# Tree-masked attention: joint K/Q transpose tile with a single evacuation, V staged and spread by groups of eight heads, normalisation and stores moved earlier

A Trainium2 kernel in Tile, reviewed for correctness before it was run.

## The reference

~~~python
import numpy as np
def setup_inputs():
    batch, heads, seq, dim = 8, 12, 512, 64
    depth = int(np.log2(seq))
    return {
        "Q": np.random.randn(batch, heads, seq, dim).astype(np.float32),
        "K": np.random.randn(batch, heads, seq, dim).astype(np.float32),
        "V": np.random.randn(batch, heads, seq, dim).astype(np.float32),
    }
def reference(Q: np.ndarray, K: np.ndarray, V: np.ndarray) -> np.ndarray:
    batch, heads, seq, dim = Q.shape
    scale = 1.0 / np.sqrt(dim)
    mask = np.zeros((seq, seq))
    for i in range(seq):
        mask[i, i] = 1
        parent = i
        while parent > 0:
            parent = (parent - 1) // 2
            mask[i, parent] = 1
    scores = np.einsum('bhqd,bhkd->bhqk', Q, K) * scale
    scores = scores + (1 - mask) * (-1e9)
    weights = np.exp(scores - np.max(scores, axis=-1, keepdims=True))
    weights = weights / (np.sum(weights, axis=-1, keepdims=True) + 1e-10)
    return np.einsum('bhqk,bhkd->bhqd', weights, V).astype(np.float32)
import numpy as _np_drawn
_drawn = setup_inputs
def setup_inputs():
    _np_drawn.random.seed(105976188)
    return _drawn()
~~~

## The kernel before

This version passed the check below.

~~~python
from contextlib import ExitStack
import numpy as np
import ml_dtypes
import concourse.bass as bass
import concourse.tile as tile
from concourse import bass_utils, mybir
from concourse._compat import with_exitstack
CODE = 2048.0
UNITS = (
    ("A", 0), ("B", 0), ("L", 3), ("L", 1), ("A", 3), ("B", 3),
    ("T", 0), ("T", 3), ("T", 2), ("T", 1),
    ("A", 2), ("B", 2), ("L", 0), ("L", 2), ("A", 1), ("B", 1),
)
ROWS = {"T": 0, "L": 32, "A": 64, "B": 96}
TOP = 6
TILE2 = (0, 12, 10, 2)
SELF = (2, 3, 2, 3)
def _psum_unit(u):
    return 9 * (u % 2) + u // 2
def _slot_layout(t):
    found = sorted((_psum_unit(u), ROWS[kind]) for u, (kind, s) in enumerate(UNITS) if s == t)
    return [r for _, r in found], [u for u, _ in found]
def _nodes(u0):
    return np.concatenate(
        [4 * (ROWS[kind] + np.arange(32)) + t for kind, t in UNITS[u0:u0 + 4]]
    )
def _path(n):
    return [1.0 if c == "1" else -1.0 for c in bin(n + 1)[3:]]
def _mask_codes():
    k1 = np.zeros((64, 128), np.float32)
    q1 = np.zeros((64, 4, 128), np.float32)
    k2 = np.zeros((64, 128), np.float32)
    q2 = np.zeros((64, 4, 96), np.float32)
    def key(codes, row, bits, col, node):
        path = _path(node)
        assert len(path) <= bits
        codes[row:row + len(path), col] = np.array(path) * CODE
        codes[row + bits, col] = -len(path) * CODE
    def query(codes, row, bits, col, node):
        path = _path(node)[:bits]
        codes[(slice(row, row + len(path)),) + col] = path
        codes[(row + bits,) + col] = 1.0
    for c, node in enumerate(_nodes(TOP)):
        key(k1, 0, 7, c, node)
    for t in range(4):
        for c, node in enumerate(_nodes(TILE2[t])):
            key(k2, 10 * t, 9, c, node)
        for p in range(128):
            node = 4 * p + t
            query(q1, 0, 7, (t, p), node)
            if p >= 32:
                query(q2, 10 * (SELF[t] if p < 64 else t), 9, (t, p - 32), node)
    both = np.concatenate([k1, q1.reshape(64, -1), k2, q2.reshape(64, -1)], axis=1)
    return np.concatenate([both, both], axis=0)
def _permutations():
    eye = np.eye(128, dtype=np.float32)
    out = [eye]
    for t in range(4):
        out += [eye[:, r:r + 32] for r in _slot_layout(t)[0]]
    return np.concatenate(out, axis=1)
@with_exitstack
def kernel_body(
    ctx: ExitStack,
    tc: tile.TileContext,
    Q: bass.AP,
    K: bass.AP,
    V: bass.AP,
    out: bass.AP,
):
    nc = tc.nc
    B, H, S, D = Q.shape
    P = nc.NUM_PARTITIONS
    assert S == 512 and D == 64 and P == 128 and (B * H) % 4 == 0
    scale = float(1.0 / np.sqrt(D))
    NQ = B * H // 4
    NP = 2 * NQ
    fp32 = mybir.dt.float32
    bf16 = mybir.dt.bfloat16
    AF = mybir.ActivationFunctionType
    ALU = mybir.AluOpType
    Qr = Q.rearrange("b h (p t) d -> p (b h) (t d)", t=4)
    Kr = K.rearrange("b h (p t) d -> p (b h) (t d)", t=4)
    Vr = V.rearrange("b h (p t) d -> p (b h) (t d)", t=4)
    Or = out.rearrange("b h (p t) d -> p (b h) (t d)", t=4)
    const_np = np.concatenate([_permutations(), _mask_codes()], axis=1)
    const_dram = nc.inline_tensor(const_np.astype(ml_dtypes.bfloat16), name="tree_consts")
    ctx.enter_context(tc.manual_schedule())
    consts = ctx.enter_context(tc.tile_pool(name="consts", bufs=1))
    loads = ctx.enter_context(tc.tile_pool(name="loads", bufs=8))
    work = ctx.enter_context(tc.tile_pool(name="work", bufs=4))
    etpool = ctx.enter_context(tc.tile_pool(name="etpool", bufs=3))
    small = ctx.enter_context(tc.tile_pool(name="small", bufs=4))
    opool = ctx.enter_context(tc.tile_pool(name="opool", bufs=9))
    psS = ctx.enter_context(tc.tile_pool(name="psS", bufs=1, space=bass.MemoryType.PSUM))
    psT = ctx.enter_context(tc.tile_pool(name="psT", bufs=1, space=bass.MemoryType.PSUM))
    psO = ctx.enter_context(tc.tile_pool(name="psO", bufs=1, space=bass.MemoryType.PSUM))
    ctile = consts.tile([P, const_np.shape[1]], bf16)
    nc.sync.dma_start(out=ctile[:, :], in_=const_dram.ap())
    ident = ctile[:, 0:128]
    perms = [ctile[:, 128 + 128 * t:256 + 128 * t] for t in range(4)]
    k1code = ctile[:, 640:768]
    q1code = ctile[:, 768:1280]
    k2code = ctile[:, 1280:1408]
    q2code = ctile[:, 1408:1792]
    warm = small.tile([P, 1], fp32, name="warm")
    nc.vector.memset(warm[:, :], 0.0)
    nc.scalar.activation(out=warm[:, :], in_=warm[:, :], func=AF.Exp, scale=scale)
    NV = 3
    NE = 3
    vts, e2s = [], []
    for n in range(NE):
        e2_n = consts.tile([P, 2, 4, 128], bf16, name=f"e2_{n}")
        nc.vector.memset(e2_n[:, :, :, 0:32], 0.0)
        e2s.append(e2_n)
    for n in range(NV):
        vt_n = consts.tile([P, 4, 5, D + 2], bf16, name=f"vt{n}")
        nc.vector.memset(vt_n[:, :, :, D:D + 1], 1.0)
        vts.append(vt_n)
    qsts, ksts, vsts = {}, {}, {}
    qTs, kTs, qps, kps, obs, ets, ofs = {}, {}, {}, {}, {}, {}, {}
    def load_one(name, kept, src, q, parts=1):
        st = loads.tile([P, 4, 4, D], bf16, name=name)
        n = 4 // parts
        for j in range(parts):
            nc.gpsimd.dma_start(
                out=st[:, n * j:n * j + n, :, :].rearrange("p h t d -> p h (t d)"),
                in_=src[:, 4 * q + n * j:4 * q + n * j + n, :],
            )
        kept[q] = st
    def load(q, parts=1):
        load_one("kst", ksts, Kr, q, parts)
        load_one("qst", qsts, Qr, q, parts)
        load_one("vst", vsts, Vr, q)
    def spread_top(q):
        vt, vst = vts[q % NV], vsts[q]
        for j in range(4):
            nc.gpsimd.tensor_copy(
                out=vt[32 * j:32 * j + 32, :, 0, 0:D], in_=vst[0:32, :, UNITS[TOP + j][1], :]
            )
    def spread_leaves(q):
        vt, vst = vts[q % NV], vsts[q]
        for r in range(2):
            p = 64 if r else 0
            nc.vector.tensor_copy(
                out=vt[p:p + 64, :, 1 + r:4 + r:2, 0:D], in_=vst[64:128, :, r:3 + r:2, :]
            )
    def spread_l7(q):
        vt, vst = vts[q % NV], vsts[q]
        def copy(quad, tiles, slots):
            nc.vector.tensor_copy(
                out=vt[32 * quad:32 * quad + 32, :, tiles, 0:D], in_=vst[32:64, :, slots, :]
            )
        copy(0, slice(2, 5, 2), slice(0, 4, 3))
        copy(1, slice(2, 3), slice(2, 3))
        copy(1, slice(4, 5), slice(1, 2))
        copy(2, slice(1, 2), slice(3, 4))
        copy(2, slice(3, 4), slice(0, 1))
        copy(3, slice(1, 4, 2), slice(1, 3))
    def transpose_k(i):
        kp = psT.tile([P, 32, 32], bf16, name="kp")
        kps[i] = kp
        for t in range(4):
            u = _slot_layout(t)[1]
            step = u[1] - u[0]
            for a in range(2):
                if u[2] - u[1] == step:
                    dst = kp[64 * a:64 * a + 64, u[0]:u[3] + 1:step, :]
                else:
                    dst = kp[64 * a:64 * a + 64, u[0]:u[0] + 2 * (u[2] - u[0]), :].rearrange(
                        "p (x y) c -> p x y c", x=2
                    )[:, :, 0:2, :]
                nc.tensor.transpose(
                    out=dst,
                    in_=ksts[i // 2][:, 2 * (i % 2) + a, t, :],
                    identity=perms[t],
                )
    def evac_k(i):
        kT = work.tile([P, 16, 32], bf16, name="kT")
        kTs[i] = kT
        src = kps[i][:, 0:18, :]
        src = bass.AP(
            src.tensor, src.offset, [list(src.ap[0]), [32, 8], [9 * 32, 2], [1, 32]]
        )
        nc.vector.tensor_copy(
            out=kT[:, :, :].rearrange("p (x y) c -> p x y c", y=2), in_=src
        )
    def transpose_q(i):
        qp = psT.tile([P, 4, 128], bf16, name="qp")
        qps[i] = qp
        for t in range(4):
            for a in range(2):
                nc.tensor.transpose(
                    out=qp[64 * a:64 * a + 64, t, :],
                    in_=qsts[i // 2][:, 2 * (i % 2) + a, t, :],
                    identity=ident,
                )
    def evac_q(i):
        qT = work.tile([P, 4, 128], bf16, name="qT")
        qTs[i] = qT
        nc.vector.tensor_copy(out=qT[:, :, :], in_=qps[i][:, :, :])
    def keys(i, a, u):
        return kTs[i][64 * a:64 * a + 64, u:u + 4, :].rearrange("p u c -> p (u c)")
    def scores1(i):
        sp = psS.tile([P, 2, 512], fp32, name="s1")
        for a in range(2):
            nc.tensor.matmul(
                out=sp[:, a, :], lhsT=k1code[64 * a:64 * a + 64, :],
                rhs=q1code[64 * a:64 * a + 64, :], start=True, stop=False,
            )
        for a in range(2):
            nc.tensor.matmul(
                out=sp[:, a, :], lhsT=keys(i, a, TOP),
                rhs=qTs[i][64 * a:64 * a + 64, :, :].rearrange("p t c -> p (t c)"),
                start=False, stop=True,
            )
        et = etpool.tile([P, 2, 4, 128], bf16, name="e1")
        nc.scalar.activation(
            out=et[:, :, :, :].rearrange("p a t c -> p (a t c)"),
            in_=sp[:, :, :].rearrange("p a c -> p (a c)"),
            func=AF.Exp, scale=scale,
        )
        ets[i] = et
    def scores2(i):
        sp = psS.tile([P, 2, 4, 128], fp32, name="s2")
        for a in range(2):
            nc.tensor.matmul(
                out=sp[:, a, :, 32:128], lhsT=k2code[64 * a:64 * a + 64, :],
                rhs=q2code[64 * a:64 * a + 64, :].rearrange("p (t c) -> p t c", t=4),
                start=True, stop=False,
            )
        steps = ((2, 2, 32, 128), (0, 2, 32, 64), (3, 3, 32, 128), (1, 3, 32, 64),
                 (0, 0, 64, 128), (1, 1, 64, 128))
        for t, tile2, lo, hi in steps:
            for a in range(2):
                nc.tensor.matmul(
                    out=sp[:, a, t, lo:hi], lhsT=keys(i, a, TILE2[tile2]),
                    rhs=qTs[i][64 * a:64 * a + 64, t, lo:hi],
                    start=False, stop=(t, tile2) == (1, 1),
                )
        nc.scalar.activation(
            out=e2s[i % NE][:, :, :, 32:128].rearrange("p a t c -> p (a t) c"),
            in_=sp[:, :, :, 32:128].rearrange("p a t c -> p (a t) c"),
            func=AF.Exp, scale=scale,
        )
    def values(i, a):
        hh = 2 * (i % 2) + a
        if a == 0:
            obs[i] = psO.tile([P, 2, 512], fp32, name="ob")
        ob, e1, e2, vt = obs[i], ets[i], e2s[i % NE], vts[(i // 2) % NV]
        def o(t, lo=0, hi=128):
            return ob[lo:hi, a, 65 * t:65 * t + 65]
        for t in range(4):
            nc.tensor.matmul(
                out=o(t), lhsT=e1[:, a, t, :], rhs=vt[:, hh, 0, 0:D + 1],
                start=t == 0, stop=False,
            )
        for t in (2, 3):
            nc.tensor.matmul(
                out=o(t), lhsT=e2[:, a, t, :], rhs=vt[:, hh, 1 + t, 0:D + 1],
                start=False, stop=False,
            )
        for t in (0, 1):
            for lo, tile2 in ((0, SELF[t]), (64, t)):
                nc.tensor.matmul(
                    out=o(t, lo, lo + 64), lhsT=e2[:, a, t, lo:lo + 64],
                    rhs=vt[:, hh, 1 + tile2, 0:D + 1],
                    start=False, stop=t == 1,
                )
    def norm(i):
        q, r = divmod(i, 2)
        if r == 0:
            ofs[q] = opool.tile([P, 4, 4, D], fp32, name="of")
        o4 = obs[i][:, :, 0:260].rearrange("p a (t c) -> p a t c", c=D + 1)
        rec = small.tile([P, 2, 4, 1], fp32, name="rec")
        nc.vector.reciprocal(out=rec[:, :, :, :], in_=o4[:, :, :, D:D + 1])
        nc.vector.tensor_tensor(
            out=ofs[q][:, 2 * r:2 * r + 2, :, :],
            in0=o4[:, :, :, 0:D],
            in1=rec[:, :, :, :].to_broadcast([P, 2, 4, D]),
            op=ALU.mult,
        )
    def store(eng, q, h0=0, n=4):
        eng.dma_start(
            out=Or[:, 4 * q + h0:4 * q + h0 + n, :],
            in_=ofs[q][:, h0:h0 + n, :, :].rearrange("p h t d -> p h (t d)"),
        )
    AHEAD = 6
    BEHIND = 6
    load(0, 2)
    load(1)
    load(2)
    for i in range(2):
        transpose_k(i)
        transpose_q(i)
        evac_k(i)
        evac_q(i)
    spread_top(0)
    spread_leaves(0)
    spread_l7(0)
    loaded, stored = 3, 0
    for i in range(NP + 2):
        q, r = divmod(i, 2)
        if 2 <= i:
            norm(i - 2)
        if i < NP:
            scores1(i)
        if 1 <= i <= NP:
            values(i - 1, 0)
        if i < NP:
            scores2(i)
        if 1 <= i <= NP:
            values(i - 1, 1)
        if i + 2 < NP:
            transpose_k(i + 2)
            transpose_q(i + 2)
            evac_k(i + 2)
            evac_q(i + 2)
        if q + 1 < NQ:
            if r == 0:
                spread_l7(q + 1)
                spread_top(q + 1)
            else:
                spread_leaves(q + 1)
        if loaded < min(NQ, q + 1 + AHEAD):
            load(loaded)
            loaded += 1
        behind = BEHIND if loaded < NQ else 0
        if stored < NQ - 1 and 2 * (stored + behind) + 4 <= i and (r == 1 or loaded == NQ):
            store(nc.gpsimd, stored)
            stored += 1
        if i == NP:
            store(nc.sync, NQ - 1, 0, 2)
    assert loaded == NQ and stored == NQ - 1
    store(nc.sync, NQ - 1, 2, 1)
    store(nc.scalar, NQ - 1, 3, 1)
_INS = ['Q', 'K', 'V']
_OUTS = [((8, 12, 512, 64), 'float32')]
def kernel(**inputs):
    import numpy as _np
    import concourse.bacc as _bacc
    import concourse.tile as _tile
    from concourse import mybir as _mybir
    from concourse.bass_utils import run_bass_kernel_spmd as _run
    nc = _bacc.Bacc("TRN2", target_bir_lowering=False, num_devices=1)
    arrays, args = {}, []
    for name in _INS:
        a = _np.ascontiguousarray(inputs[name])
        if a.dtype.kind in "iu":
            a = a.astype(_np.int64)
        arrays[f"in_{name}_dram"] = a
        args.append(nc.dram_tensor(f"in_{name}_dram", a.shape, _mybir.dt.from_np(a.dtype), kind="ExternalInput").ap())
    for i, (shape, dtype) in enumerate(_OUTS):
        dt = _mybir.dt.from_np(_np.dtype(dtype))
        args.append(nc.dram_tensor(f"out_{i}_dram", shape, dt, kind="ExternalOutput").ap())
    with _tile.TileContext(nc) as tc:
        kernel_body(tc, *args)
    r = _run(nc, [arrays], core_ids=[0])
    got = tuple(r.results[0][f"out_{i}_dram"] for i in range(len(_OUTS)))
    return got[0]
~~~

## The change

The change cuts the number of VectorE and GpSimd instructions per head pair. K and Q are transposed into one two-bank PSUM tile, using a column permutation for Q that matches K's interleaved layout, and a single copy evacuates both. V is staged and rearranged by groups of eight heads, with each level-7 spread expressed as one strided copy per quadrant. Normalisation follows directly after the value matmuls of the same pair, so the pipeline ends one iteration sooner.

~~~diff
--- before.py
+++ after.py
@@ -53,9 +53,9 @@
     both = np.concatenate([k1, q1.reshape(64, -1), k2, q2.reshape(64, -1)], axis=1)
     return np.concatenate([both, both], axis=0)
 def _permutations():
     eye = np.eye(128, dtype=np.float32)
-    out = [eye]
+    out = [eye[:, r:r + 32] for r in (0, 64, 32, 96)]
     for t in range(4):
         out += [eye[:, r:r + 32] for r in _slot_layout(t)[0]]
     return np.concatenate(out, axis=1)
 @with_exitstack
@@ -86,8 +86,9 @@
     const_dram = nc.inline_tensor(const_np.astype(ml_dtypes.bfloat16), name="tree_consts")
     ctx.enter_context(tc.manual_schedule())
     consts = ctx.enter_context(tc.tile_pool(name="consts", bufs=1))
     loads = ctx.enter_context(tc.tile_pool(name="loads", bufs=8))
+    vloads = ctx.enter_context(tc.tile_pool(name="vloads", bufs=5))
     work = ctx.enter_context(tc.tile_pool(name="work", bufs=4))
     etpool = ctx.enter_context(tc.tile_pool(name="etpool", bufs=3))
     small = ctx.enter_context(tc.tile_pool(name="small", bufs=4))
     opool = ctx.enter_context(tc.tile_pool(name="opool", bufs=9))
@@ -95,9 +96,9 @@
     psT = ctx.enter_context(tc.tile_pool(name="psT", bufs=1, space=bass.MemoryType.PSUM))
     psO = ctx.enter_context(tc.tile_pool(name="psO", bufs=1, space=bass.MemoryType.PSUM))
     ctile = consts.tile([P, const_np.shape[1]], bf16)
     nc.sync.dma_start(out=ctile[:, :], in_=const_dram.ap())
-    ident = ctile[:, 0:128]
+    qperm = ctile[:, 0:128]
     perms = [ctile[:, 128 + 128 * t:256 + 128 * t] for t in range(4)]
     k1code = ctile[:, 640:768]
     q1code = ctile[:, 768:1280]
     k2code = ctile[:, 1280:1408]
@@ -112,13 +113,13 @@
         e2_n = consts.tile([P, 2, 4, 128], bf16, name=f"e2_{n}")
         nc.vector.memset(e2_n[:, :, :, 0:32], 0.0)
         e2s.append(e2_n)
     for n in range(NV):
-        vt_n = consts.tile([P, 4, 5, D + 2], bf16, name=f"vt{n}")
+        vt_n = consts.tile([P, 8, 5, D + 2], bf16, name=f"vt{n}")
         nc.vector.memset(vt_n[:, :, :, D:D + 1], 1.0)
         vts.append(vt_n)
     qsts, ksts, vsts = {}, {}, {}
-    qTs, kTs, qps, kps, obs, ets, ofs = {}, {}, {}, {}, {}, {}, {}
+    qTs, kTs, kqps, obs, ets, ofs = {}, {}, {}, {}, {}, {}
     def load_one(name, kept, src, q, parts=1):
         st = loads.tile([P, 4, 4, D], bf16, name=name)
         n = 4 // parts
         for j in range(parts):
@@ -126,79 +127,77 @@
                 out=st[:, n * j:n * j + n, :, :].rearrange("p h t d -> p h (t d)"),
                 in_=src[:, 4 * q + n * j:4 * q + n * j + n, :],
             )
         kept[q] = st
+    def load_v(q):
+        o, half = divmod(q, 2)
+        if half == 0:
+            vsts[o] = vloads.tile([P, 8, 4, D], bf16, name="vst")
+        nc.gpsimd.dma_start(
+            out=vsts[o][:, 4 * half:4 * half + 4, :, :].rearrange("p h t d -> p h (t d)"),
+            in_=Vr[:, 4 * q:4 * q + 4, :],
+        )
     def load(q, parts=1):
         load_one("kst", ksts, Kr, q, parts)
         load_one("qst", qsts, Qr, q, parts)
-        load_one("vst", vsts, Vr, q)
-    def spread_top(q):
-        vt, vst = vts[q % NV], vsts[q]
+        load_v(q)
+    def spread_top(o, h0=0, h1=8):
         for j in range(4):
             nc.gpsimd.tensor_copy(
-                out=vt[32 * j:32 * j + 32, :, 0, 0:D], in_=vst[0:32, :, UNITS[TOP + j][1], :]
-            )
-    def spread_leaves(q):
-        vt, vst = vts[q % NV], vsts[q]
-        for r in range(2):
-            p = 64 if r else 0
-            nc.vector.tensor_copy(
-                out=vt[p:p + 64, :, 1 + r:4 + r:2, 0:D], in_=vst[64:128, :, r:3 + r:2, :]
-            )
-    def spread_l7(q):
-        vt, vst = vts[q % NV], vsts[q]
-        def copy(quad, tiles, slots):
-            nc.vector.tensor_copy(
-                out=vt[32 * quad:32 * quad + 32, :, tiles, 0:D], in_=vst[32:64, :, slots, :]
-            )
-        copy(0, slice(2, 5, 2), slice(0, 4, 3))
-        copy(1, slice(2, 3), slice(2, 3))
-        copy(1, slice(4, 5), slice(1, 2))
-        copy(2, slice(1, 2), slice(3, 4))
-        copy(2, slice(3, 4), slice(0, 1))
-        copy(3, slice(1, 4, 2), slice(1, 3))
-    def transpose_k(i):
-        kp = psT.tile([P, 32, 32], bf16, name="kp")
-        kps[i] = kp
-        for t in range(4):
-            u = _slot_layout(t)[1]
-            step = u[1] - u[0]
-            for a in range(2):
-                if u[2] - u[1] == step:
-                    dst = kp[64 * a:64 * a + 64, u[0]:u[3] + 1:step, :]
-                else:
-                    dst = kp[64 * a:64 * a + 64, u[0]:u[0] + 2 * (u[2] - u[0]), :].rearrange(
-                        "p (x y) c -> p x y c", x=2
-                    )[:, :, 0:2, :]
-                nc.tensor.transpose(
-                    out=dst,
-                    in_=ksts[i // 2][:, 2 * (i % 2) + a, t, :],
-                    identity=perms[t],
-                )
-    def evac_k(i):
-        kT = work.tile([P, 16, 32], bf16, name="kT")
-        kTs[i] = kT
-        src = kps[i][:, 0:18, :]
+                out=vts[o % NV][32 * j:32 * j + 32, h0:h1, 0, 0:D],
+                in_=vsts[o][0:32, h0:h1, UNITS[TOP + j][1], :],
+            )
+    def spread_leaves(o, r, h0=0, h1=8):
+        p = 64 if r else 0
+        nc.vector.tensor_copy(
+            out=vts[o % NV][p:p + 64, h0:h1, 1 + r:4 + r:2, 0:D],
+            in_=vsts[o][64:128, h0:h1, r:3 + r:2, :],
+        )
+    def spread_l7(o, quad, h0=0, h1=8):
+        first, slot, step = ((2, 0, 3), (2, 2, -1), (1, 3, -3), (1, 1, 1))[quad]
+        src = vsts[o][32:64, h0:h1, slot, :]
         src = bass.AP(
-            src.tensor, src.offset, [list(src.ap[0]), [32, 8], [9 * 32, 2], [1, 32]]
+            src.tensor, src.offset, [list(src.ap[0]), list(src.ap[1]), [step * D, 2], [1, D]]
         )
         nc.vector.tensor_copy(
-            out=kT[:, :, :].rearrange("p (x y) c -> p x y c", y=2), in_=src
-        )
-    def transpose_q(i):
-        qp = psT.tile([P, 4, 128], bf16, name="qp")
-        qps[i] = qp
+            out=vts[o % NV][32 * quad:32 * quad + 32, h0:h1, first:first + 3:2, 0:D], in_=src
+        )
+    def transpose_one(dst, i, a, t, units, st, perm):
+        step = units[1] - units[0]
+        if units[2] - units[1] == step:
+            dst = dst[64 * a:64 * a + 64, units[0]:units[3] + 1:step, :]
+        else:
+            gap = units[2] - units[0]
+            dst = dst[64 * a:64 * a + 64, units[0]:units[0] + 2 * gap, :].rearrange(
+                "p (x y) c -> p x y c", x=2
+            )[:, :, 0:2, :]
+        nc.tensor.transpose(
+            out=dst, in_=st[i // 2][:, 2 * (i % 2) + a, t, :], identity=perm
+        )
+    def transpose(i):
+        kqp = psT.tile([P, 2, 32, 32], bf16, name="kqp")
+        kqps[i] = kqp
         for t in range(4):
             for a in range(2):
-                nc.tensor.transpose(
-                    out=qp[64 * a:64 * a + 64, t, :],
-                    in_=qsts[i // 2][:, 2 * (i % 2) + a, t, :],
-                    identity=ident,
+                transpose_one(kqp[:, 0, :, :], i, a, t, _slot_layout(t)[1], ksts, perms[t])
+        for t in range(4):
+            for a in range(2):
+                transpose_one(
+                    kqp[:, 1, :, :], i, a, t, [2 * t, 2 * t + 1, 2 * t + 9, 2 * t + 10],
+                    qsts, qperm,
                 )
-    def evac_q(i):
-        qT = work.tile([P, 4, 128], bf16, name="qT")
-        qTs[i] = qT
-        nc.vector.tensor_copy(out=qT[:, :, :], in_=qps[i][:, :, :])
+    def evac(i):
+        kq = work.tile([P, 2, 16, 32], bf16, name="kq")
+        kTs[i] = kq[:, 0, :, :]
+        qTs[i] = kq[:, 1, :, :].rearrange("p (t u) c -> p t (u c)", t=4)
+        src = kqps[i][:, :, 0:18, :]
+        src = bass.AP(
+            src.tensor, src.offset,
+            [list(src.ap[0]), [1024, 2], [32, 8], [9 * 32, 2], [1, 32]],
+        )
+        nc.vector.tensor_copy(
+            out=kq[:, :, :, :].rearrange("p k (x y) c -> p k x y c", y=2), in_=src
+        )
     def keys(i, a, u):
         return kTs[i][64 * a:64 * a + 64, u:u + 4, :].rearrange("p u c -> p (u c)")
     def scores1(i):
         sp = psS.tile([P, 2, 512], fp32, name="s1")
@@ -242,12 +241,12 @@
             in_=sp[:, :, :, 32:128].rearrange("p a t c -> p (a t) c"),
             func=AF.Exp, scale=scale,
         )
     def values(i, a):
-        hh = 2 * (i % 2) + a
+        hh = 2 * (i % 4) + a
         if a == 0:
             obs[i] = psO.tile([P, 2, 512], fp32, name="ob")
-        ob, e1, e2, vt = obs[i], ets[i], e2s[i % NE], vts[(i // 2) % NV]
+        ob, e1, e2, vt = obs[i], ets[i], e2s[i % NE], vts[(i // 4) % NV]
         def o(t, lo=0, hi=128):
             return ob[lo:hi, a, 65 * t:65 * t + 65]
         for t in range(4):
             nc.tensor.matmul(
@@ -287,49 +286,52 @@
     AHEAD = 6
     BEHIND = 6
     load(0, 2)
     load(1)
+    spread_top(0, 0, 4)
     load(2)
+    spread_top(0, 4, 8)
+    load(3)
     for i in range(2):
-        transpose_k(i)
-        transpose_q(i)
-        evac_k(i)
-        evac_q(i)
-    spread_top(0)
-    spread_leaves(0)
-    spread_l7(0)
-    loaded, stored = 3, 0
-    for i in range(NP + 2):
+        transpose(i)
+        evac(i)
+    for h in (0, 4):
+        for r in range(2):
+            spread_leaves(0, r, h, h + 4)
+        for j in range(4):
+            spread_l7(0, j, h, h + 4)
+    loaded, stored = 4, 0
+    for i in range(NP + 1):
         q, r = divmod(i, 2)
-        if 2 <= i:
-            norm(i - 2)
         if i < NP:
             scores1(i)
         if 1 <= i <= NP:
             values(i - 1, 0)
         if i < NP:
             scores2(i)
         if 1 <= i <= NP:
             values(i - 1, 1)
+            norm(i - 1)
         if i + 2 < NP:
-            transpose_k(i + 2)
-            transpose_q(i + 2)
-            evac_k(i + 2)
-            evac_q(i + 2)
-        if q + 1 < NQ:
-            if r == 0:
-                spread_l7(q + 1)
-                spread_top(q + 1)
+            transpose(i + 2)
+            evac(i + 2)
+        o = i // 4 + 1
+        if o < NQ // 2:
+            if i % 4 == 0:
+                spread_top(o)
+            if i % 4 < 2:
+                spread_l7(o, 2 * (i % 4))
+                spread_l7(o, 2 * (i % 4) + 1)
             else:
-                spread_leaves(q + 1)
+                spread_leaves(o, i % 4 - 2)
         if loaded < min(NQ, q + 1 + AHEAD):
             load(loaded)
             loaded += 1
         behind = BEHIND if loaded < NQ else 0
-        if stored < NQ - 1 and 2 * (stored + behind) + 4 <= i and (r == 1 or loaded == NQ):
+        if stored < NQ - 1 and 2 * (stored + behind) + 3 <= i and (r == 1 or loaded == NQ):
             store(nc.gpsimd, stored)
             stored += 1
-        if i == NP:
+        if i == NP - 1:
             store(nc.sync, NQ - 1, 0, 2)
     assert loaded == NQ and stored == NQ - 1
     store(nc.sync, NQ - 1, 2, 1)
     store(nc.scalar, NQ - 1, 3, 1)
~~~

## The check

The check is the build for the chip, then a run in the instruction-level simulator with its race detector on. The run must end, and the outputs must be finite and agree with the reference within bounds. The ways it can end:

A. it passes
B. a data race: two accesses to the same memory (SBUF, PSUM or DRAM) that nothing orders, a PSUM bank conflict among them
C. a semaphore race: a wait that different increments can meet, or an increment or clear that is not ordered with a wait and can change what the wait sees
D. deadlock or hang: instructions wait on each other for ever, whether the build finds the cycle, the simulator stops, or the run times out
E. NaN or inf turns up in an output or on the way
F. wrong values: finite, but they differ from the reference by more than the check allows
G. a read of memory that was never written or still holds another tile's data, or an access out of bounds
H. the build refuses the kernel: no space, an operand or instruction that the hardware rules do not allow, or a check of the builder such as low-precision accumulation
I. the chip stops the program with an error

## The review, before the run

**PSUM space.** `s1`, `s2` and `ob` take two banks each. `kqp` is [P, 2, 32, 32] bf16, 4096 bytes, so two banks. The total is eight, as before. Plane 0 and plane 1 each fill one bank, and the furthest transpose view ends at unit 24 of 32, so no transpose crosses a bank.

**Q permutation.** The units are `[2 * t, 2 * t + 1, 2 * t + 9, 2 * t + 10]`, with step 1 and then 8, so the `else` branch runs with `gap` 9.
- The column blocks of `qperm` are rows 0, 64, 32, 96.
- The evacuation reads unit 2x+y at PSUM index x+9y. Units 4t to 4t+3 therefore come from 2t, 2t+9, 2t+1, 2t+10, which hold rows 0, 32, 64, 96. The order is natural, as `qTs` needs.
- The four values of t cover 0..7 and 9..16 once each. The unwritten units 8 and 17 are never read.
- Runs are 32 bf16 on 64-byte boundaries. That satisfies the PSUM page of the Trainium skill on paired 2-byte transpose writes.

**`kqp` and `kq` reuse.** `transpose(i + 2)` waits for `evac(i + 1)`, which is earlier in the DVE stream. `kq` has four buffers and about three are live. All waits point backwards in program order, so no cycle appears.

**`ob`.** `norm(i - 1)` now follows `values(i - 1, 1)`, before the next iteration writes `ob`. One buffer is enough.

**V staging.** Octet o is spread in iterations 4(o-1) to 4o-1 and first used by `values(4 * o, 0)` in iteration 4o+1.
- Quads 2 and 3 are loaded before the loop, so octet 1 is ready at i=0. Later octets are also loaded in time.
- Quad 10 opens octet 5 at i=8 and takes octet 0's slot, whose spreads ended before the loop.
- The second half-tile DMA follows the first on the same GpSimd queue, so it inherits the reuse wait.
- `vts[o % NV]` overwrites octet o-3, last read in iteration 4o-8.
- Head index `2 * (i % 4) + a` and tile `(i // 4) % NV` agree with the loads.

**`spread_l7`.** The table gives tiles (2,4) from slots (0,3), (2,4) from (2,1), (1,3) from (3,0), and (1,3) from (1,2). These equal the six old copies. Together with the leaves they fill slots 1–4 on all partitions, and `spread_top` fills slot 0.

**Load and store counts.** Loading starts at 4 and reaches 24 at i=34.
- Stores run on odd i from 15 to 33 (ten), then once per iteration from 34 to 45 (twelve), then at 47. That gives 23, so the assertion holds.
- Quad s is complete at iteration 2s+2 and its store needs i ≥ 2s+3.
- At i=47 `norm(46)` precedes the sync store of heads 0–1. Heads 2 and 3 leave after `norm(47)`.
- `of` reaches nine tiles at i=17 with nine buffers. The tenth, at i=19, reuses tile 0, whose store was issued at i=15.

**SBUF.** The additions are a few KiB, well inside the budget. Numerics are unchanged.

**Least trusted.** Two hand-built access patterns are new in form.
- `evac` reads four free dims, `[1024, 2], [32, 8], [9 * 32, 2], [1, 32]`. The SBUF page of the Trainium skill describes a 4-D operand layout with the partition count held separately, so this fits exactly if `tensor_copy` has the full layout.
- `spread_l7` uses negative steps of -64 and -192 elements. The addresses stay inside the tile: slot 3 goes back to 0, and slot 2 to 1. The same page reports backwards VectorE reads working. Even a tracker that kept only a rough range would still overlap the DMA's half-tile write.

Chances: A 0.81, B 0.03, C 0.01, D 0.02, E 0.01, F 0.03, G 0.02, H 0.06, I 0.01.

Forecast: A

## The result

The version passed the check. It also gave the right result on a Trainium2 chip.

## An earlier try

An earlier version of this change read memory that it had not written, or went out of bounds:

~~~text
RuntimeError: Attempt to read data for sbuf tensor vst_121 (id: 21) accessed memory that's partially uninitialized
~~~

From that version to this one:

~~~diff
--- before.py
+++ after.py
@@ -287,18 +287,20 @@
     BEHIND = 6
     load(0, 2)
     load(1)
+    spread_top(0, 0, 4)
     load(2)
+    spread_top(0, 4, 8)
+    load(3)
     for i in range(2):
         transpose(i)
         evac(i)
-    spread_top(0)
     for h in (0, 4):
         for r in range(2):
             spread_leaves(0, r, h, h + 4)
         for j in range(4):
             spread_l7(0, j, h, h + 4)
-    loaded, stored = 3, 0
-    for i in range(NP + 2):
+    loaded, stored = 4, 0
+    for i in range(NP + 1):
         q, r = divmod(i, 2)
         if i < NP:
             scores1(i)
~~~

## Which parts matter

Each of these was run through the same check:

- the change without its part at lines 57 to 57 (from `out = [eye]`) of the kernel before: gave wrong values ("output 0 (8, 12, 512, 64): relative error 6.565e-01 (under 2e-2 is asked for); farthest at (3, 3, 371, 48): 1.5026435852050781 for -1.8638914823532104")

## Why

**V staging decides the case.** An octet's `vst` is filled by two DMAs, one per quad, and every in-loop spread reads all eight heads. Such a spread is therefore safe only when both loads stand before it in the code.

The earlier try had `loaded, stored = 3, 0` and only `load(0, 2)`, `load(1)` and `load(2)` before the loop. At i=0, `o = i // 4 + 1` is 1, so `spread_top(o)` and two `spread_l7` calls read octet 1, which is quads 2 and 3. `load(loaded)` for quad 3 stood later in the same trip, so heads 4–7 were unwritten. The simulator answered "accessed memory that's partially uninitialized" on a `vst` tile.

The tool text does not name the octet, but the count leaves only octet 1:
- Octet 0 had both quads before the loop.
- Octet 2 is first read at i=4. In that try its quads 4 and 5 were loaded at i=1 and i=2.

This version adds `load(3)` before the loop. Quads 4, 5, 6 and 7 then load at i=0 to 3, and quad k from 8 on loads at i=2(k-6). Octet o is first spread at i=4(o-1), so from octet 4 on its second quad arrives at i=4o-10, always earlier.

The same step also split and moved `spread_top(0)` and shortened the loop. By count, trip i=49 of the old range had no work. These parts were not run separately.

**The Q permutation.** The evacuation reads PSUM unit x+9y into unit 2x+y. The Q blocks are written to units 2t, 2t+1, 2t+9, 2t+10, so the second and third blocks change places on the way out. The order `(0, 64, 32, 96)` undoes that.

With `out = [eye]` kept, partitions 32–63 and 64–95 of Q swap while `q1code`, `q2code` and the output rows stay in natural order. That run gave a relative error of 6.565e-01. Its farthest element is at row 371 = 4·92 + 3, so p=92, inside a swapped block.

**Single-buffered PSUM.** `kqp` has one buffer: `transpose(i + 2)` comes after `evac(i + 1)` in code order. `ob` has one buffer: `norm(i - 1)` stands before the next trip's `values(i, 0)`. The four two-bank tiles fill PSUM exactly. A second buffer for any of them would find no bank (not run).

**The spreads.** In `spread_l7` the table `((2, 0, 3), (2, 2, -1), (1, 3, -3), (1, 1, 1))` reproduces the six old copies. A wrong sign on -1 would stay inside the tile and fetch slot 3 for slot 1, giving wrong values (not run).

**Head numbering and stores.** `hh = 2 * (i % 4) + a` goes with `vts[(i // 4) % NV]`. Keeping `i % 2` would read heads 0–3 for every pair (not run). Quad s is normalised by trip 2s+2, and quads 0 to 22 are stored no earlier than 2s+3. For quad 23, the `nc.sync` store at i=47 takes only heads 0–1, which `norm(46)` has just written.

**Not settled.** Only one part was left out in a run. The order of `norm`, the five `vloads` buffers and the new store threshold rest on counting plus the pass. No timing is shown.

## On a chip

A simulator pass alone leaves open how the 2-byte transposes land in PSUM; the Trainium skill's PSUM page says they are written as paired 4-byte words, and the code's runs of 32 elements on 64-byte boundaries meet its condition. The stated run on a Trainium2 chip gave the right result, which settles this for these inputs. Nothing shown says how often it was run or how fast it was.

## The review in hindsight

The forecast was right. The step that decided it was "Quads 2 and 3 are loaded before the loop, so octet 1 is ready at i=0", which is the condition the earlier try broke. The other strong step was tracing the Q blocks through the evacuation: units "2t, 2t+9, 2t+1, 2t+10, which hold rows 0, 32, 64, 96". The left-out run confirmed that this reordering is required.

There are two real, small flaws. "Later octets are also loaded in time" was stated without the schedule, although the margin was what needed counting; working out i=4o-10 against 4(o-1) closes it from octet 4 on, and the loads of quads 4 to 7 at i=0 to 3 close it for octets 2 and 3. "The additions are a few KiB" is low: five 4096-byte `vst` buffers against eight of 2048 add 4 KiB, and the three wider `vt` tiles add 7920 bytes, about 12 KiB in all. That is still harmless.

The place given least trust was the pair of hand-built access patterns. Both were accepted, while the fault that had occurred in this change lay in a preload missing before the loop, so that the spreads of octet 1 at i=0 stood before the load of quad 3. The letter G received only 0.02, which the count for octet 1 supported.

## What to carry to other kernels

When a staging tile grows so that several loads fill it, recount the preloads: the first in-loop reader needs every part that it reads loaded before it in code order, and here one missing preload gave a read of partly unwritten memory. When two evacuations with different layouts are merged into one strided copy, push the block order through the copy and check that the permutation on the writing side inverts it. Here the omitted permutation produced finite but wrong values, with the worst row inside a swapped block.
